# A change to a kernel

A Trainium2 kernel in Tile. Each change is traced through the code before it is run; then its result is given, and at the end why.

## The inputs

From the reference program:

~~~python
D_MODEL = 1024
BATCH = 1
SEQ = 256
DEPTH = 1
HEAD_DIM = 64
MIX_WIDTH = D_MODEL
ATT_HEADS = 8
GDN_HEADS = 8
ATT_WIDTH = ATT_HEADS * HEAD_DIM
GDN_WIDTH = GDN_HEADS * HEAD_DIM
MOBA_BLOCK = 256
MOBA_TOPK = 3
MOBA_QCHUNK = 32
GDN_CHUNK = 64
CONV_WIDTH = 4
D_FF = 4 * D_MODEL
REL_BUCKETS = 32
REL_MAX_EXACT = 16
REL_MAX_DIST = 128
EPS = 1e-6
IN_SIZES = [ATT_WIDTH, ATT_WIDTH, ATT_WIDTH, 3 * GDN_WIDTH, GDN_WIDTH, GDN_HEADS, GDN_HEADS]
IN_COLS = sum(IN_SIZES)
CONV_WIDTH_2 = D_MODEL
CONV_K = 3
RET_HEADS = 4
RET_QK_DIM = D_MODEL // RET_HEADS
RET_V_DIM = 2 * RET_QK_DIM
RET_QK = RET_HEADS * RET_QK_DIM
RET_V = RET_HEADS * RET_V_DIM
CHUNK = 128
ROPE_BASE = 10000.0
D_FF_2 = -(-8 * D_MODEL // (3 * 256)) * 256
IN_SIZES_2 = (CONV_WIDTH_2, CONV_WIDTH_2, CONV_WIDTH_2, RET_QK, RET_QK, RET_V, RET_V, D_MODEL, D_MODEL)
N_IN = sum(IN_SIZES_2)
_drawn_inputs = setup_inputs
def setup_inputs(seed=0):
    out = dict(first_inputs(seed))
    for name, value in second_inputs(seed + 1).items():
        if name != "x":
            out[name + "_2"] = value
    return out
def setup_inputs(seed=0):
    import zlib
    import numpy as np
    out = dict(_drawn_inputs(seed))
    spreads = {}
    factors = {'g_ret_2': 6.306, 'g_ffn_2': 3.732}
    for name, (base, spread) in spreads.items():
        noise = np.random.default_rng([zlib.crc32(name.encode()), seed]).standard_normal(out[name].shape)
        drawn = base * np.exp(spread * noise) if base else spread * noise
        out[name] = __import__('jax').numpy.asarray(drawn.astype(out[name].dtype))
    for name, factor in factors.items():
        out[name] = (out[name] * factor).astype(out[name].dtype)
    return out
~~~

## The kernel

This version passes the check below.

~~~python
import math
from contextlib import ExitStack, contextmanager
import numpy as np
import concourse.bass as bass
import concourse.tile as tile
from concourse import mybir
from concourse._compat import with_exitstack
from concourse.masks import make_identity
F32 = mybir.dt.float32
F32R = mybir.dt.float32r
AF = mybir.ActivationFunctionType
ALU = mybir.AluOpType
AX = mybir.AxisListType
PSUM = bass.MemoryType.PSUM
S = 256
D = 1024
NH = 8
EPS = 1e-6
NEG = -1e30
FF1 = 4096
FF2 = 2816
GATE_H = ("sq", "sq", "xh", None, "ln")
GATE_L = ("xs", "xs", "xl", None, "g")
TAIL = 4
GMAJ = (0, 1)
FILL = (10, 2, 0.6, 1.3)
BANKS = {"mm": 3, "sd": 3, "at": 2}
SLOTS = {"t": 24, "g": 22, "j": 2, "n": 4, "h": 5, "k": 8}
def shape_constants():
    p = np.arange(128)
    i, c = p % 64, p // 64
    j = np.arange(64)
    f32 = np.float32
    items = {}
    freqs = f32(10000.0) ** (-np.arange(0, 256, 2, dtype=f32) / f32(256))
    ang = np.arange(S, dtype=f32)[None, :] * freqs[:, None].astype(f32)
    items["cos"] = np.cos(ang)
    items["sin"] = np.sin(ang)
    items["tri"] = i[:, None] <= j[None, :]
    items["ones_bd"] = c[:, None] == c[None, :]
    items["ntri"] = -1.0 * ((c[:, None] == c[None, :]) & (p[:, None] <= p[None, :]))
    items["aft"] = (c[:, None] == c[None, :]) & (p[:, None] > p[None, :])
    for s in (16, 32):
        items[f"lev{s}"] = (
            (i[:, None] // (2 * s) == j[None, :] // (2 * s))
            & (i[:, None] % (2 * s) >= s)
            & (j[None, :] % (2 * s) < s)
        )
    items["eye16"] = np.tile((np.arange(16)[:, None] == np.arange(16)[None, :]).reshape(1, 256), (128, 1))
    n = np.arange(S)
    m = np.arange(2)[None, :, None] * 128 + p[:, None, None]
    items["dpos"] = np.maximum(n[None, None, :] - m, 0).reshape(128, -1)
    items["dneg"] = np.maximum(m - n[None, None, :], 0).reshape(128, -1)
    items["rmask"] = (i[:, None] // 16) == np.arange(4)[None, :]
    items["chunk"] = c[:, None] == np.arange(2)[None, :]
    d = np.arange(256)
    big = 16 + (np.log(np.maximum(d, 1).astype(f32) / f32(16)) / f32(math.log(8.0)) * f32(16)).astype(np.int32)
    bucket = np.where(d < 16, d, np.minimum(big, 31))
    hot = np.zeros((128, 256))
    hot[:32] = np.arange(32)[:, None] == bucket[None, :]
    items["hot"] = hot
    order = ("tri", "ones_bd", "ntri", "aft", "chunk", "rmask", "lev16", "lev32", "eye16", "hot",
             "cos", "sin", "dpos", "dneg")
    offs, cols, o = {}, [], 0
    for k in order:
        v = items[k]
        w = v.shape[1]
        if o % 512 + w > 512 or k == "cos":
            cols.append(np.zeros((128, -o % 512), f32))
            o += -o % 512
        offs[k] = (o, w)
        cols.append(v.astype(f32))
        o += w
    return np.ascontiguousarray(np.concatenate(cols, axis=1)), offs
CONST, COFF = shape_constants()
NMIX = COFF["cos"][0] // 512
@with_exitstack
def body(ctx: ExitStack, tc: tile.TileContext, I: dict, cst: bass.AP, out: bass.AP, dbg=None):
    nc = tc.nc
    P = 128
    def dump(name, ap):
        if dbg is not None:
            dbg(name, ap)
    const = ctx.enter_context(tc.tile_pool(name="const", bufs=1))
    wpool = ctx.enter_context(tc.tile_pool(name="wpool", bufs=1))
    xpool = ctx.enter_context(tc.tile_pool(name="xpool", bufs=1))
    small = ctx.enter_context(tc.tile_pool(name="small", bufs=3))
    psum = ctx.enter_context(tc.tile_pool(name="psum", bufs=1, space=PSUM))
    dram = ctx.enter_context(tc.tile_pool(name="dram", bufs=1, space=bass.MemoryType.DRAM))
    uid = [0]
    def nm(s):
        uid[0] += 1
        return f"{s}_{uid[0]}"
    def T2(name, dt=F32, shape=None, tag="t"):
        return xpool.tile(shape or [P, 512], dt, tag=tag, name=nm(name), bufs=SLOTS[tag])
    def G2(name, dt=F32, shape=None):
        return T2(name, dt, shape, "g")
    def T1(name, tag="h"):
        return xpool.tile([P, 256], F32, tag=tag, name=nm(name), bufs=SLOTS[tag])
    def sm(name, n):
        return small.tile([P, n], F32, tag=f"{name}{n}", name=nm(name))
    def bank(tag):
        return psum.tile([P, 512], F32, tag=tag, name=nm(tag), bufs=BANKS[tag])
    def mmps():
        return bank("mm")
    def sdps():
        return bank("sd")
    def atps():
        return bank("at")
    def act(o, i, f, **kw):
        nc.scalar.activation(o, i, f, **kw)
    def tt(o, a, b, op, eng=None):
        (eng or nc.vector).tensor_tensor(o, a, b, op=op)
    def stt(o, a, s, b, op0, op1):
        nc.vector.scalar_tensor_tensor(o, a, s, b, op0=op0, op1=op1)
    MUL, ADD, SUB, MAX = ALU.mult, ALU.add, ALU.subtract, ALU.max
    x = xpool.tile([P, 2, D], F32, tag="x", name="x")
    xin = I["x"][0].rearrange("(t p) d -> p t d", p=P)
    for t in range(2):
        for gs in (slice(0, 512), slice(512, D)):
            nc.sync.dma_start(x[:, t, gs], xin[:, t, gs])
    last, started = {}, []
    @contextmanager
    def after(what):
        if what in last:
            with tc.issue_after(last[what].ins):
                yield
        else:
            yield
    def row_bcast(name, eng=None):
        a = I[name]
        h = [xpool.tile([P, 512], F32, tag="wb", name=nm("wb"), bufs=4) for _ in range(2)]
        with after("pow"):
            for i in range(2):
                (eng or nc.gpsimd).dma_start(h[i], bass.AP(tensor=a.tensor, offset=a.offset + i * 512,
                                                           ap=[[0, P], [1, 512]]))
        return h
    wb_pre = row_bcast("pre_mix_norm", nc.scalar)
    ident = const.tile([P, P], F32, name="ident")
    make_identity(nc, ident)
    neghalf = const.tile([P, 32], F32, name="neghalf")
    nc.gpsimd.memset(neghalf, -0.5)
    ones = const.tile([P, P], F32, name="ones")
    nc.gpsimd.memset(ones, 1.0)
    zero = const.tile([P, 256], F32, name="zero")
    nc.gpsimd.memset(zero, 0.0)
    act(zero[:, 0:1], zero[:, 0:1], AF.Square)
    CT = {}
    def load_consts(first, n):
        for i in range(first, first + n):
            CT[i] = T2("cs")
            with after("pow"):
                nc.gpsimd.dma_start(CT[i], cst[:, i * 512:(i + 1) * 512])
    def C(name):
        o, w = COFF[name]
        return CT[o // 512][:, o % 512:o % 512 + w]
    def load_w(w, k0, nk, c0, ncol):
        raw = wpool.tile([P, nk, ncol], F32, tag="raw", name=nm("raw"), bufs=3)
        nc.sync.dma_start(raw, w[k0 * P:(k0 + nk) * P, c0:c0 + ncol].rearrange("(k p) n -> p k n", p=P))
        H = wpool.tile([P, nk, ncol], F32R, tag="wh", name=nm("wh"), bufs=6)
        L = wpool.tile([P, nk, ncol], F32R, tag="wl", name=nm("wl"), bufs=6)
        n = len(started)
        started.append(1)
        with after(GATE_H[n] if n < len(GATE_H) else None):
            act(H, raw, AF.Copy)
        with after(GATE_L[n] if n < len(GATE_L) else None):
            tt(L, raw, H.bitcast(F32), SUB)
        return H, L
    def mm(o, a, b, start=True, stop=True):
        nc.tensor.matmul(o, a, b, start=start, stop=stop)
    def mm3(o, lh, ll, rh, rl, start, stop):
        mm(o, lh, rh, start, False)
        mm(o, lh, rl, False, False)
        mm(o, ll, rh, False, stop)
    class Chan:
        def __init__(self, n, name, tags="tt"):
            self.h, self.l = [], []
            self.grow(n, name, tags)
        def grow(self, n, name, tags):
            self.h += [T2(name + "h", F32R, [P, 2, S], tags[0]) for _ in range(n // 2)]
            self.l += [T2(name + "l", F32R, [P, 2, S], tags[1]) for _ in range(n // 2)]
        def at(self, k, t=None):
            s = slice(0, S) if t is None else slice(t * P, (t + 1) * P)
            return self.h[k // 2][:, k % 2, s], self.l[k // 2][:, k % 2, s]
    def gemm_tok_steps(w, c0, X, evac):
        ps = [mmps() for _ in range(2)]
        for q in range(4):
            H, L = load_w(w, 2 * q, 2, c0, 512)
            for t in range(2):
                for k in range(2):
                    kk = 2 * q + k
                    mm3(ps[t], *X.at(kk, t), H[:, k, :], L[:, k, :], kk == 0, kk == 7)
            if q == 3:
                for t in range(2):
                    evac(t, ps[t])
            yield 2.6
    def gemm_ch_steps(w, c0, X, evac):
        ps = mmps()
        for f in range(2):
            H, L = load_w(w, 0, 8, c0 + f * P, P)
            o = ps[:, f * 256:(f + 1) * 256]
            for k in range(8):
                XH, XL = X.at(k)
                mm(o, H[:, k, :], XH, k == 0, False)
                mm(o, H[:, k, :], XL, False, False)
                mm(o, L[:, k, :], XH, False, k == 7)
            if f == 1:
                evac(ps)
            yield 2.6
    def gemm_tok(*a):
        for _ in gemm_tok_steps(*a):
            pass
    def gemm_ch(*a):
        for _ in gemm_ch_steps(*a):
            pass
    class GemmK:
        def __init__(self, w, nk):
            self.w, self.nk, self.k, self.ps, self.held = w, nk, 0, None, {}
        def load(self, kk):
            if self.ps is None:
                self.ps = [[mmps(), mmps()], [mmps(), atps()]]
            if kk not in self.held:
                self.held[kk] = load_w(self.w, kk, 1, 0, D)
            return self.held[kk]
        def use(self, X, kk, t, g):
            H, L = self.load(kk)
            gs = slice(g * 512, (g + 1) * 512)
            mm3(self.ps[t][g], *X.at(kk, t), H[:, 0, gs], L[:, 0, gs], kk == 0, kk == self.nk - 1)
        def step(self, X):
            for t in range(2):
                for g in range(2):
                    self.use(X, self.k, t, g)
            self.k += 1
        def finish(self, X, tail=((0, TAIL), (1, TAIL))):
            while self.k < self.nk - sum(c for t, c in tail if t == 0):
                self.step(X)
            at = [self.k, self.k]
            for n, (t, c) in enumerate(tail):
                ks = range(at[t], at[t] + c)
                at[t] += c
                if at[t] == self.nk and t in GMAJ:
                    for kk in ks:
                        self.load(kk)
                    for g in range(2):
                        for kk in ks:
                            self.use(X, kk, t, g)
                else:
                    for kk in ks:
                        for g in range(2):
                            self.use(X, kk, t, g)
            return self.ps
    def gemm_k(w, nk, X, *a):
        return GemmK(w, nk).finish(X, *a)
    def gemm_head(groups, X):
        ps = [[None] * 2 for _ in groups]
        def use(gr, q, t, H, L):
            if q == 0:
                ps[gr][t] = atps() if (gr, t) == (0, 1) else mmps()
            for k in range(2):
                kk = 2 * q + k
                mm3(ps[gr][t], *X.at(kk, t), H[:, k, :], L[:, k, :], kk == 0, kk == 7)
            if q == 3:
                groups[gr][2](t, ps[gr][t])
        chunks = [(gr, q) for gr in range(2) for q in range(4)]
        for part in (chunks[:6], chunks[6:]):
            W = [load_w(groups[gr][0], 2 * q, 2, groups[gr][1], 512) for gr, q in part]
            for t in range(2):
                for (gr, q), hl in zip(part, W):
                    use(gr, q, t, *hl)
    def rstd(o, ss, n, dim):
        ms = sm("ms", n)
        nc.vector.tensor_scalar(ms, ss, 1.0 / dim, EPS, op0=MUL, op1=ADD)
        tt(o, ms, neghalf[:, :n], ALU.pow, nc.gpsimd)
    def split_T(ps, X, k0, t, scale=None):
        for j in range(2):
            v = ps[:, j * 256:(j + 1) * 256].rearrange("p (k n) -> p k n", k=2)
            hv = X.h[k0 // 2 + j][:, :, t * P:(t + 1) * P]
            lv = X.l[k0 // 2 + j][:, :, t * P:(t + 1) * P]
            if scale is None:
                last["xh"] = nc.scalar.activation(hv, v, AF.Copy)
                last["xl"] = nc.vector.tensor_tensor(lv, v, hv.bitcast(F32), op=SUB)
            else:
                act(hv, v, AF.Copy, scale=scale)
                stt(lv, v, scale, hv.bitcast(F32), MUL, SUB)
    GS = [slice(0, 512), slice(512, D)]
    def rms_of(srcs):
        ss = sm("ss", 2)
        for i in range(2):
            last["sq"] = nc.scalar.activation(T2("junk", tag="j"), srcs[i], AF.Square, scale=1.0 / 32, accum_out=ss[:, i:i + 1])
        ms, r = sm("ms", 1), sm("r", 1)
        stt(ms, ss[:, 0:1], EPS, ss[:, 1:2], ADD, ADD)
        last["pow"] = nc.gpsimd.tensor_tensor(r, ms, neghalf[:, :1], op=ALU.pow)
        return r
    def rms_row(xt, wb):
        r = rms_of([xt[:, gs] for gs in GS])
        xs = [T2("xs", tag="n") for _ in range(2)]
        for i in range(2):
            tt(xs[i], xt[:, GS[i]], wb[i], MUL)
        for i in range(2):
            last["xs"] = nc.vector.tensor_scalar(xs[i], xs[i], r, None, op0=MUL)
        return xs
    def rms_T(xt, wb, X, t):
        for i, xs in enumerate(rms_row(xt, wb)):
            ps = atps() if i else sdps()
            for k in range(4):
                nc.tensor.transpose(ps[:, k * P:(k + 1) * P], xs[:, k * P:(k + 1) * P], ident)
            split_T(ps, X, 4 * i, t)
    def post_norm_add(ps, wb, xt):
        r = rms_of(ps)
        tmp = [T2("pw", tag="n") for _ in range(2)]
        for i in range(2):
            tt(tmp[i], ps[i], wb[i], MUL)
        for i in range(2):
            stt(xt[:, GS[i]], tmp[i], r, xt[:, GS[i]], MUL, ADD)
    X = Chan(8, "xT")
    for t in range(2):
        rms_T(x[:, t, :], wb_pre, X, t)
    load_consts(0, 1)
    rows = const.tile([P, P], F32, name="rows")
    nc.gpsimd.memset(rows, 0.0)
    gnw_ = I["gdn_norm_w"]
    with after("pow"):
        nc.gpsimd.dma_start(rows[0:48, :], I["conv_w"][0].rearrange("j (f p) -> (j f) p", p=P))
        nc.gpsimd.dma_start(rows[48:72, :], I["w_conv_2"][0].rearrange("j (f p) -> (j f) p", p=P))
        nc.gpsimd.dma_start(rows[72:88, :], I["g_ret_2"][0].rearrange("(f p) -> f p", p=P))
        nc.gpsimd.dma_start(rows[88:89, :], bass.AP(tensor=gnw_.tensor, offset=gnw_.offset, ap=[[0, 2], [1, 64]]))
    chan = const.tile([P, P], F32, name="chan")
    tap1 = lambda j, f: chan[:, j * 12 + f:j * 12 + f + 1]
    tap2 = lambda j, f: chan[:, 48 + j * 8 + f:49 + j * 8 + f]
    gret = lambda f: chan[:, 72 + f:73 + f]
    gnw = chan[:, 88:89]
    def head_scalars(names):
        h = const.tile([P, 8 * 2 if names[0] == "A_log" else 8], F32, name=nm("hs"))
        w = h.shape[1] // 2
        with after("pow"):
            for i, n in enumerate(names):
                a = I[n]
                nc.gpsimd.dma_start(h[:, i * w:(i + 1) * w], bass.AP(tensor=a.tensor, offset=a.offset, ap=[[0, P], [1, w]]))
        return h
    hs = head_scalars(("A_log", "dt_bias"))
    load_consts(1, NMIX - 1)
    def log1p_exp_neg_abs(src, n):
        a, u, w, l, d, rw = (sm("lp" + c, n) for c in "auwldr")
        act(a, src, AF.Abs)
        act(u, a, AF.Exp, scale=-1.0)
        nc.vector.tensor_scalar(w, u, 1.0, None, op0=ADD)
        last["ln"] = nc.scalar.activation(l, w, AF.Ln)
        stt(d, w, -1.0, u, ADD, SUB)
        nc.vector.reciprocal(rw, w)
        tt(d, d, rw, MUL)
        tt(l, l, d, SUB)
        return l
    w_in = I["w_in"][0]
    def h8(ap):
        return ap.rearrange("p (h d) -> p h d", h=8)
    def a4(ap):
        return ap.rearrange("p (a n) -> p a n", a=4)
    def hb(ap):
        return ap[:, :, None].to_broadcast([P, 8, 64])
    def cb(name):
        return C(name)[:, None, :].to_broadcast([P, 8, 64])
    def pe(ap, e):
        return ap.rearrange("p (a e d) -> p a e d", a=4, e=2)[:, :, e, :]
    Y, Z, V = [None] * 6, [None] * 2, [None] * 2
    QT, KT = [None] * 2, [None] * 2
    BIAS, LG, PT = {}, {}, {}
    mix = Chan(0, "mix")
    def qkv(i):
        def conv_evac(ps):
            acc = T2("acc", tag="j")
            y = T2("y", tag="n")
            for j in range(2):
                f = 2 * i + j
                xp = ps[:, j * S:(j + 1) * S]
                a = acc[:, j * S:(j + 1) * S]
                act(a, xp, AF.Copy, scale=tap1(3, f))
                for tap, sh in ((2, 1), (1, 2), (0, 3)):
                    stt(a[:, sh:], xp[:, :S - sh], tap1(tap, f), a[:, sh:], MUL, ADD)
            act(y, acc, AF.Silu)
            Y[i] = y.rearrange("p (j n) -> p j n", j=2)
            dump(f"y{i}", y)
        yield from gemm_ch_steps(w_in, 1536 + 256 * i, X, conv_evac)
    def att_in(i):
        def qk_evac(ps):
            s_ = T2("aqk")
            act(s_, ps, AF.Copy)
            (QT if i < 2 else KT)[i % 2] = s_.rearrange("p (a n) -> p a n", a=2)
        yield from gemm_ch_steps(w_in, 256 * i, X, qk_evac)
    def z_in():
        def z_evac(t, ps):
            Z[t] = T2("z")
            act(Z[t], ps, AF.Silu)
        yield from gemm_tok_steps(w_in, 3072, X, z_evac)
    def v_in():
        def v_evac(t, ps):
            V[t] = T2("av")
            act(V[t], ps, AF.Copy)
        yield from gemm_tok_steps(w_in, 1024, X, v_evac)
    vd = dram.tile([8, 512], F32, name="vd")
    def bias_in():
        relT = const.tile([32, 8], F32, name="relT")
        with after("pow"):
            nc.gpsimd.dma_start(relT, I["rel_bias"].rearrange("h b -> b h"))
        vps = sdps()
        mm(vps[:8, :256], relT, C("hot")[:32, :])
        vec = T2("vec", tag="j")
        nc.gpsimd.memset(vec, NEG)
        nc.vector.tensor_copy(vec[:8, 127:383], vps[:8, :256])
        nc.gpsimd.dma_start(vd, vec[:8, :])
    def bias_tile(a, e):
        v = vd[:, :]
        b = T2("bias")
        nc.gpsimd.dma_start(b, bass.AP(tensor=v.tensor, offset=v.offset + (4 * a + e) * 512,
                                       ap=[[1, P], [1024, 2], [1, 256]]))
        BIAS[a, e] = b.rearrange("p (a k) -> p a k", a=2)[:, :, ::-1]
    def logits(a, e):
        er = slice(e * 64, (e + 1) * 64)
        pl0, pl1 = atps(), atps()
        for j in range(2):
            q_, k_ = QT[a][er, j, :], KT[a][er, j, :]
            mm(pl0[:, j * P:(j + 1) * P], q_[:, 0:P], k_[:, 0:P])
            mm(pl1[:, j * S:(j + 1) * S], q_[:, P:S], k_)
        bs = BIAS[a, e]
        lg0, lg1 = T1("lg0", "k"), T2("lg1")
        l0 = lg0.rearrange("p (j k) -> p j k", j=2)
        l1 = lg1.rearrange("p (j k) -> p j k", j=2)
        stt(l0, pl0[:, 0:S].rearrange("p (j k) -> p j k", j=2), 0.125, bs[:, :, P:S], MUL, ADD)
        stt(l1, pl1.rearrange("p (j k) -> p j k", j=2), 0.125, bs, MUL, ADD)
        nm_, sm_, rs_ = sm("nmx", 4), sm("sme", 4), sm("rse", 4)
        nc.vector.tensor_reduce(nm_[:, 0:2], l0, axis=AX.X, op=MAX, negate=True)
        nc.vector.tensor_reduce(nm_[:, 2:4], l1, axis=AX.X, op=MAX, negate=True)
        for j in range(2):
            act(l0[:, j, :], l0[:, j, :], AF.Exp, bias=nm_[:, j:j + 1], accum_out=sm_[:, j:j + 1])
            act(l1[:, j, :], l1[:, j, :], AF.Exp, bias=nm_[:, 2 + j:3 + j], accum_out=sm_[:, 2 + j:3 + j])
        nc.vector.reciprocal(rs_, sm_)
        for j in range(2):
            nc.vector.tensor_scalar(l0[:, j, :], l0[:, j, :], rs_[:, j:j + 1], None, op0=MUL)
            nc.vector.tensor_scalar(l1[:, j, :], l1[:, j, :], rs_[:, 2 + j:3 + j], None, op0=MUL)
        LG[a, e] = l0, l1
        yield 1.3
    def probs_T(a, e):
        l0, l1 = LG[a, e]
        pt0, pt1 = T2("pt0"), T1("pt1", "k")
        pp, pp1 = atps(), atps()
        for j in range(2):
            nc.tensor.transpose(pp[:, j * S:j * S + P], l0[:, j, :], ident)
            nc.tensor.transpose(pp[:, j * S + P:(j + 1) * S], l1[:, j, 0:P], ident)
            nc.tensor.transpose(pp1[:, j * P:(j + 1) * P], l1[:, j, P:S], ident)
        act(pt0, pp, AF.Copy)
        act(pt1, pp1[:, 0:S], AF.Copy)
        PT[a, e] = pt0.rearrange("p (j n) -> p j n", j=2), pt1.rearrange("p (j n) -> p j n", j=2)
        yield 0.7
    def att_out(a):
        mix.grow(2, "mix", "tt")
        po = atps()
        for j in range(2):
            for e in range(2):
                er = slice(e * 64, (e + 1) * 64)
                h = 2 * (2 * a + j) + e
                hc = slice(h * 64, (h + 1) * 64)
                mm(po[er, j * S:(j + 1) * S], V[0][:, hc], PT[a, e][0][:, j, :], True, False)
                mm(po[er, j * S + P:(j + 1) * S], V[1][:, hc], PT[a, e][1][:, j, :], False, True)
        act(mix.h[a], po.rearrange("p (j n) -> p j n", j=2), AF.Copy)
        tt(mix.l[a], po.rearrange("p (j n) -> p j n", j=2), mix.h[a].bitcast(F32), SUB)
        dump(f"oatt{a}", mix.h[a].bitcast(F32).rearrange("p j n -> p (j n)"))
        yield 2.0
    def fill():
        yield from qkv(2)
        yield from qkv(3)
        yield "k"
        yield from qkv(0)
        bias_in()
        yield from qkv(1)
        yield "q"
        yield from qkv(4)
        yield from qkv(5)
        yield "v"
        bias_tile(0, 0)
        yield from att_in(0)
        yield from att_in(2)
        yield from logits(0, 0)
        bias_tile(0, 1)
        yield from att_in(1)
        yield from logits(0, 1)
        bias_tile(1, 0)
        yield from z_in()
        yield "z"
        yield from probs_T(0, 0)
        yield from att_in(3)
        yield from logits(1, 0)
        bias_tile(1, 1)
        yield from probs_T(0, 1)
        yield from v_in()
        yield from logits(1, 1)
        yield from att_out(0)
        yield from probs_T(1, 0)
        yield from w_out_steps(2)
        yield from probs_T(1, 1)
        yield from att_out(1)
    side, passed = fill(), set()
    def go(what):
        while what not in passed if isinstance(what, str) else what > 0:
            c = next(side, None)
            if c is None:
                return
            if isinstance(c, str):
                passed.add(c)
            elif not isinstance(what, str):
                what -= c
    wout = GemmK(I["w_out"][0], 8)
    def w_out_steps(upto):
        while wout.k < upto:
            wout.step(mix)
            yield 2.6
    H, L = load_w(w_in, 0, 8, 3584, 16)
    pab = sdps()
    for k in range(8):
        XH, XL = X.at(k)
        mm(pab[:16, :S], H[:, k, :], XH, k == 0, False)
        mm(pab[:16, :S], H[:, k, :], XL, False, False)
        last["pab"] = nc.tensor.matmul(pab[:16, :S], L[:, k, :], XH, start=False, stop=k == 7)
    abT = T1("abT")
    last["ab"] = nc.vector.tensor_copy(abT[:16, :S], pab[:16, :S])
    go(0.1)
    with after("pab"):
        pc = sdps()
        nc.tensor.transpose(pc[:, :P], rows, ident)
    nc.vector.tensor_copy(chan, pc[:, :P])
    pab2 = sdps()
    for t in range(2):
        nc.tensor.transpose(pab2[:, t * 16:(t + 1) * 16], abT[:16, t * P:(t + 1) * P], ident[:16, :16])
    ab = sm("ab", 32)
    nc.vector.tensor_copy(ab, pab2[:, :32])
    ab = ab.rearrange("p (t c) -> p t c", t=2)
    nA = sm("nA", 8)
    with after("xh"):
        act(nA, hs[:, 0:8], AF.Exp)
    xa = sm("xa", 16)
    tt(xa.rearrange("p (t h) -> p t h", t=2), ab[:, :, 0:8], hs[:, None, 8:16].to_broadcast([P, 2, 8]), ADD)
    beta = sm("beta", 16)
    act(beta.rearrange("p (t h) -> p t h", t=2), ab[:, :, 8:16], AF.Exp, scale=-1.0)
    nc.vector.tensor_scalar(beta, beta, 1.0, None, op0=ADD)
    nc.vector.reciprocal(beta, beta)
    sp = log1p_exp_neg_abs(xa, 16)
    stt(sp, xa, 0.0, sp, MAX, ADD)
    g = sm("g", 16)
    last["g"] = nc.vector.scalar_tensor_tensor(
        g.rearrange("p (t h) -> p t h", t=2), sp.rearrange("p (t h) -> p t h", t=2), -1.0,
        nA[:, None, :].to_broadcast([P, 2, 8]), op0=MUL, op1=MUL)
    dump("g", g)
    dump("beta", beta)
    go(4)
    def tile_h(ap, t):
        return ap[:, t * 8:(t + 1) * 8]
    R1 = [G2("R1") for _ in range(2)]
    for t in range(2):
        tt(h8(R1[t]), hb(tile_h(g, t)), cb("tri"), MUL)
    gm = sm("gm", 32)
    tt(gm.rearrange("p (t c h) -> p t c h", t=2, c=2),
       g.rearrange("p (t h) -> p t h", t=2)[:, :, None, :].to_broadcast([P, 2, 2, 8]),
       C("chunk")[:, None, :, None].to_broadcast([P, 2, 2, 8]), MUL)
    EU, EB, EA = [], [], []
    for t in range(2):
        px = sdps()
        mm(px, C("ones_bd"), R1[t], True, False)
        mm(h8(px), C("ntri"), hb(tile_h(g, t)), False, True)
        ea = G2("ea")
        act(ea, px, AF.Abs)
        EA.append(ea)
    pg = sdps()
    mm(pg[:, 0:16], C("ntri"), g)
    mm(pg[:, 16:32], C("aft"), g)
    mm(pg[:, 32:64], ones, gm)
    for t in range(2):
        ee = G2("ee")
        act(ee, EA[t], AF.Exp, scale=-1.0)
        eb = G2("eb")
        tt(h8(eb), h8(ee), hb(tile_h(beta, t)), MUL, nc.gpsimd)
        eu = G2("eu")
        tt(h8(eu), h8(ee), cb("tri"), MUL, nc.gpsimd)
        EU.append(eu)
        EB.append(eb)
        dump(f"eu{t}", eu)
    EC, ER, GL, FB = sm("ec", 16), sm("er", 16), sm("gl", 32), sm("fb", 16)
    act(EC, pg[:, 0:16], AF.Exp, scale=-1.0)
    act(ER, pg[:, 16:32], AF.Exp)
    act(GL, pg[:, 32:64], AF.Exp)
    tt(FB, beta, EC, MUL)
    go(4)
    def tok_major(i0, t):
        ps = sdps()
        for f in range(4):
            nc.tensor.transpose(ps[:, f * P:(f + 1) * P], Y[i0 + f // 2][:, f % 2, t * P:(t + 1) * P], ident)
        return ps
    def inv_norm(p_, name):
        sq = G2("sq")
        act(sq, p_, AF.Square)
        ss = sm("ss" + name, 8)
        nc.vector.tensor_reduce(ss, h8(sq), axis=AX.X, op=ADD)
        r = sm("rn" + name, 8)
        rstd(r, ss, 8, 1.0)
        return r
    def turned(src):
        ps = sdps()
        for a in range(4):
            nc.tensor.transpose(ps[:, a * P:(a + 1) * P], src[:, a * P:(a + 1) * P], ident)
        return ps
    def pair_products(kt, rt, out, scale):
        ga = sdps(), sdps()
        for c in range(2):
            cr = slice(c * 64, (c + 1) * 64)
            for a in range(4):
                for e in range(2):
                    er = slice(e * 64, (e + 1) * 64)
                    mm(ga[e][cr, a * 64:(a + 1) * 64], a4(kt)[er, a, cr], a4(rt)[er, a, cr])
        for e in range(2):
            tt(pe(out, e), a4(ga[e][:, 0:256]), pe(scale, e), MUL)
    UN, BS = 64 * 65, 16 * 65
    md, td, ud = (dram.tile([128, BS], F32, name=n) for n in ("md", "td", "ud"))
    def in_units(d, t, c):
        d = d[:, :]
        return bass.AP(tensor=d.tensor, offset=d.offset + (16 * t + c) * UN, ap=[[64, 64], [2 * UN, 8], [1, 64]])
    def in_blocks(d):
        d = d[:, :]
        return bass.AP(tensor=d.tensor, offset=d.offset, ap=[[BS, P], [64, 16], [1, 16]])
    go("k")
    KBE, KD, KT_, MM, BL = [], [], [], [], []
    for d in (td, ud):
        with after("g"):
            nc.gpsimd.dma_start(d[:, :].rearrange("p (r n) -> p r n", r=5),
                                zero[:, None, :208].to_broadcast([P, 5, 208]))
    go(1)
    pk = [tok_major(2, t) for t in range(2)]
    rk = [inv_norm(pk[t], "k") for t in range(2)]
    go(2.6)
    kn = [G2("kn") for t in range(2)]
    for t in range(2):
        tt(h8(kn[t]), h8(pk[t]), hb(rk[t]), MUL)
    for t in range(2):
        kt = G2("kt")
        act(kt, turned(kn[t]), AF.Copy)
        KT_.append(kt)
    go(2.6)
    for t in range(2):
        m = G2("m")
        pair_products(KT_[t], KT_[t], m, EB[t])
        MM.append(m)
        for c in range(2):
            nc.sync.dma_start(in_units(md, t, c), h8(m)[c * 64:(c + 1) * 64])
        dump(f"kn{t}", kn[t])
        dump(f"m{t}", m)
    def units(ps, lhs, rhs):
        for h in range(8):
            for c in range(2):
                cr, hc = slice(c * 64, (c + 1) * 64), slice(h * 64, (h + 1) * 64)
                mm(ps[cr, hc], lhs(cr, hc), rhs(cr, hc))
    tb_, ub_, mb_, tmp_ = (T1(n) for n in ("tb", "ub", "mb", "tmpb"))
    tb, ub, mb, tmp = (z_.rearrange("p (i j) -> p i j", i=16) for z_ in (tb_, ub_, mb_, tmp_))
    nc.gpsimd.tensor_copy(tb_, C("eye16"))
    nc.sync.dma_start(mb, in_blocks(md))
    for j in range(15):
        n, w = 15 - j, j + 1
        tt(tmp[:, :n, :w], mb[:, j + 1:, j:j + 1].to_broadcast([P, n, w]),
           tb[:, j:j + 1, :w].to_broadcast([P, n, w]), MUL, nc.gpsimd)
        tt(tb[:, j + 1:, :w], tb[:, j + 1:, :w], tmp[:, :n, :w], SUB, nc.gpsimd)
    nc.gpsimd.tensor_copy(ub, tb.rearrange("p i j -> p j i"))
    nc.sync.dma_start(in_blocks(td), tb)
    nc.sync.dma_start(in_blocks(ud), ub)
    for t in range(2):
        kbe, kd = G2("kbe"), G2("kd")
        tt(h8(kbe), h8(kn[t]), hb(tile_h(FB, t)), MUL, nc.gpsimd)
        tt(h8(kd), h8(kn[t]), hb(tile_h(ER, t)), MUL, nc.gpsimd)
        KBE.append(kbe)
        KD.append(kd)
        bl = []
        for s in (16, 32):
            b = G2("b")
            tt(h8(b), h8(MM[t]), cb(f"lev{s}"), MUL, nc.gpsimd)
            bl.append(b)
        BL.append(bl)
    go("q")
    go(1)
    VB, AT, QDT = [], [], []
    pq = [tok_major(0, t) for t in range(2)]
    rq = [inv_norm(pq[t], "q") for t in range(2)]
    go(2.6)
    qn, qd = [G2("qn") for t in range(2)], [G2("qd") for t in range(2)]
    for t in range(2):
        fq, fqd = sm("fq", 8), sm("fqd", 8)
        nc.vector.tensor_scalar(fq, rq[t], 0.125, None, op0=MUL)
        tt(fqd, fq, tile_h(EC, t), MUL)
        tt(h8(qn[t]), h8(pq[t]), hb(fq), MUL)
        tt(h8(qd[t]), h8(pq[t]), hb(fqd), MUL)
        dump(f"qn{t}", qn[t])
    qt = []
    for t in range(2):
        qt.append(G2("qt"))
        act(qt[t], turned(qn[t]), AF.Copy)
        QDT.append(G2("qdt"))
        act(QDT[t], turned(qd[t]), AF.Copy)
    go(1.3)
    for t in range(2):
        at = G2("at")
        pair_products(KT_[t], qt[t], at, EU[t])
        AT.append(at)
        dump(f"at{t}", at)
    go("v")
    go(1)
    for t in range(2):
        vb = G2("vb")
        tt(h8(vb), h8(tok_major(4, t)), hb(beta[:, t * 8:(t + 1) * 8]), MUL)
        VB.append(vb)
    go(FILL[0])
    U, T = [None] * 2, [None] * 2
    for t in range(2):
        T[t], U[t] = G2("T"), G2("U")
        for d, o in ((ud, U[t]), (td, T[t])):
            for c in range(2):
                nc.sync.dma_start(h8(o)[c * 64:(c + 1) * 64], in_units(d, t, c))
        dump(f"u16{t}", U[t])
    go(FILL[1])
    for si, s in enumerate((16, 32)):
        q, pt = [None] * 2, [None] * 2
        for t in range(2):
            ps = sdps()
            b, u0 = BL[t][si], U[t]
            units(ps, lambda cr, hc: b[cr, hc], lambda cr, hc: u0[cr, hc])
            q[t] = G2("Q")
            act(q[t], ps, AF.Copy)
        go(FILL[2])
        tn = [None] * 2
        for t in range(2):
            qq, t0 = q[t], T[t]
            if s < 32:
                pt = sdps()
                units(pt, lambda cr, hc: qq[cr, hc], lambda cr, hc: t0[cr, hc])
                tn[t] = G2("T")
                tt(tn[t], t0, pt, SUB)
        for t in range(2):
            qq, t0, u0 = q[t], T[t], U[t]
            pu = sdps()
            units(pu, lambda cr, hc: t0[cr, hc], lambda cr, hc: qq[cr, hc])
            U[t] = G2("U")
            tt(U[t], u0, pu, SUB)
        T = tn
        go(FILL[2])
    for t in range(2):
        dump(f"u{t}", U[t])
    USB, WT = [], []
    for t in range(2):
        pu = sdps()
        units(pu, lambda cr, hc: U[t][cr, hc], lambda cr, hc: VB[t][cr, hc])
        us = G2("us")
        act(us, pu, AF.Copy)
        wt = G2("wt")
        for c in range(2):
            cr = slice(c * 64, (c + 1) * 64)
            pw = sdps()
            for h in range(8):
                hc = slice(h * 64, (h + 1) * 64)
                e, a = h % 2, h // 2
                mm(pw[e * 64:(e + 1) * 64, a * 64:(a + 1) * 64], KBE[t][cr, hc], U[t][cr, hc])
            act(wt[:, c * 256:(c + 1) * 256], pw[:, :256], AF.Copy)
        USB.append(us)
        WT.append(wt.rearrange("p (c a n) -> p c a n", c=2, a=4))
        dump(f"us{t}", us)
        dump(f"wt{t}", wt)
    go("z")
    mixg = Chan(4, "mixg", "gg")
    ST = [G2("st") for _ in range(2)]
    for s_ in ST:
        nc.gpsimd.memset(s_, 0.0)
    def gdn_out(t, po):
        sq = G2("sq")
        act(sq, po, AF.Square)
        ss = sm("oss", 8)
        nc.vector.tensor_reduce(ss, h8(sq), axis=AX.X, op=ADD)
        ro = sm("ro", 8)
        rstd(ro, ss, 8, 64)
        og = G2("og")
        tt(h8(og), h8(po), hb(ro), MUL)
        tt(og, og, Z[t], MUL)
        dump(f"og{t}", og)
        yield
        split_T(turned(og), mixg, 0, t, gnw)
        yield
    late = iter(())
    for t in range(2):
        po = sdps()
        vn = USB[t]
        for c in range(2):
            n = 2 * t + c
            cr = slice(c * 64, (c + 1) * 64)
            So, Sn = ST[(n + 1) % 2], ST[n % 2]
            if n > 0:
                pw = sdps()
                for a in range(4):
                    ac = slice(a * P, (a + 1) * P)
                    mm(pw[cr, ac], WT[t][:, c, a, :], So[:, ac])
                tt(vn[cr, :], vn[cr, :], pw[cr, :], SUB)
                go(FILL[3])
                next(late, None)
            if n < 3:
                pst = sdps()
                for a in range(4):
                    ac = slice(a * P, (a + 1) * P)
                    mm(pst[:, ac], KD[t][cr, ac], vn[cr, ac])
                for e in range(2):
                    er = slice(e * 64, (e + 1) * 64)
                    dv = lambda ap: ap[er, :].rearrange("p (a e d) -> p a e d", a=4, e=2)[:, :, e, :]
                    if n == 0:
                        nc.vector.tensor_copy(dv(Sn), dv(pst))
                    else:
                        glv = GL[er, t * 16 + c * 8:t * 16 + (c + 1) * 8].rearrange("p (a e) -> p a e", e=2)[:, :, e:e + 1]
                        tt(dv(Sn), dv(So), glv.to_broadcast([64, 4, 64]), MUL, nc.gpsimd)
                        tt(dv(Sn), dv(Sn), dv(pst), ADD)
            for a in range(4):
                ac = slice(a * P, (a + 1) * P)
                if n > 0:
                    mm(po[cr, ac], QDT[t][:, a * P + c * 64:a * P + (c + 1) * 64], So[:, ac], True, False)
                for e in range(2):
                    hc = slice((2 * a + e) * 64, (2 * a + e + 1) * 64)
                    mm(po[cr, hc], AT[t][cr, hc], vn[cr, hc], n == 0, n == 0 or e == 1)
            if n < 3:
                go(FILL[3])
                next(late, None)
        late = gdn_out(t, po)
    next(late)
    go(1e9)
    next(late)
    mix.h += mixg.h
    mix.l += mixg.l
    ps = wout.finish(mix)
    wb1, wb2 = row_bcast("post_mix_norm"), row_bcast("pre_mlp_norm")
    X = Chan(8, "xT")
    for t in range(2):
        post_norm_add(ps[t], wb1, x[:, t, :])
        rms_T(x[:, t, :], wb2, X, t)
    dump("x1", x[:, 0, :])
    hid = Chan(28, "hid", "gt")
    hid.grow(4, "hid", "gg")
    def up_tok(c):
        def evac(t, ps):
            r, hf = G2("relu"), G2("hf")
            act(r, ps, AF.Relu)
            stt(hf, ps, 0.0, r, MAX, MUL)
            split_T(turned(hf), hid, 4 * c, t)
        return I["w_up"][0], 512 * c, evac
    gemm_head([up_tok(0), up_tok(1)], X)
    for i in range(4, 16):
        def up_evac(ps, i=i):
            r, hf = G2("relu"), G2("hf")
            act(r, ps, AF.Relu)
            stt(hf, ps, 0.0, r, MAX, MUL)
            hv = hf.rearrange("p (j n) -> p j n", j=2)
            act(hid.h[i], hv, AF.Copy)
            tt(hid.l[i], hv, hid.h[i].bitcast(F32), SUB)
        gemm_ch(I["w_up"][0], 256 * i, X, up_evac)
    load_consts(NMIX, 3)
    dl = head_scalars(("dec_f_2", "dec_b_2"))
    lg = sm("lg", 8)
    lp = log1p_exp_neg_abs(dl, 8)
    stt(lg, dl, 0.0, lp, ALU.min, SUB)
    DEC = []
    for h in range(4):
        dd = T2("dec")
        nc.vector.tensor_scalar(dd, C("dneg"), lg[:, 4 + h:5 + h], None, op0=MUL)
        stt(dd, C("dpos"), lg[:, h:h + 1], dd, MUL, ADD)
        act(dd, dd, AF.Exp)
        DEC.append(dd)
    ps = gemm_k(I["w_down"][0], 32, hid)
    wb1, wb2 = row_bcast("post_mlp_norm"), row_bcast("g_mix_2")
    X = Chan(8, "xT")
    for t in range(2):
        post_norm_add(ps[t], wb1, x[:, t, :])
        rms_T(x[:, t, :], wb2, X, t)
    dump("x2", x[:, 0, :])
    w2 = I["w_in_2"][0]
    VH = [[None] * 4 for _ in range(2)]
    VL = [[None] * 4 for _ in range(2)]
    def v_in2(h):
        def evac(t, ps):
            VH[t][h], VL[t][h] = G2("vh", F32R), G2("vl", F32R)
            act(VH[t][h], ps, AF.Copy)
            tt(VL[t][h], ps, VH[t][h].bitcast(F32), SUB)
        return w2, 5120 + 512 * h, evac
    gemm_head([v_in2(0), v_in2(1)], X)
    def cos2(n):
        return C(n)[:, None, :].to_broadcast([P, 2, S])
    QR, KR = [], []
    for i in range(8):
        def rot_evac(ps, i=i):
            v = ps.rearrange("p (j n) -> p j n", j=2)
            a_, b_, r_ = T2("ra"), T2("rb"), G2("rot")
            av, bv, rv = (z_.rearrange("p (j n) -> p j n", j=2) for z_ in (a_, b_, r_))
            tt(av, v, cos2("cos"), MUL)
            tt(bv, v, cos2("sin"), MUL)
            tt(rv[:, 0, :], av[:, 0, :], bv[:, 1, :], SUB)
            tt(rv[:, 1, :], bv[:, 0, :], av[:, 1, :], ADD)
            (QR if i < 4 else KR).append(rv)
            dump(f"rot{i}", r_)
        gemm_ch(w2, 3072 + 256 * i, X, rot_evac)
    PH, PL = [], []
    for h in range(4):
        ps = sdps()
        for m in range(2):
            for k in range(2):
                mm(ps[:, m * S:(m + 1) * S], KR[h][:, k, m * P:(m + 1) * P], QR[h][:, k, :], k == 0, k == 1)
        pf, ph, pl = T2("pf"), T2("ph", F32R), T2("pl", F32R)
        stt(pf, ps, 0.0625, DEC[h], MUL, MUL)
        act(ph, pf, AF.Copy)
        tt(pl, pf, ph.bitcast(F32), SUB)
        PH.append(ph)
        PL.append(pl)
    for h in (2, 3):
        gemm_tok(*v_in2(h)[:2], X, v_in2(h)[2])
    RN = [[None] * 4 for _ in range(2)]
    for h in range(4):
        for t in range(2):
            ps = sdps()
            for m in range(2):
                o = m * S + t * P
                mm3(ps, PH[h][:, o:o + P], PL[h][:, o:o + P], VH[m][h], VL[m][h], m == 0, m == 1)
            st = sm("bst", 6)
            nc.vector.bn_stats(out=st, in_=ps)
            mv = sm("bmv", 2)
            nc.vector.bn_aggr(out=mv, in_=st)
            r, nb = sm("lnr", 1), sm("lnb", 1)
            rstd(r, mv[:, 1:2], 1, 1.0)
            stt(nb, mv[:, 0:1], -1.0, r, MUL, MUL)
            RN[t][h] = T2("rn")
            act(RN[t][h], ps, AF.Identity, scale=r, bias=nb)
            dump(f"rn{t}{h}", RN[t][h])
    for h in range(4):
        def sw_evac(t, ps, h=h):
            s_ = G2("sw")
            act(s_, ps, AF.Silu)
            tt(RN[t][h], RN[t][h], s_, MUL)
        gemm_tok(w2, 7168 + 512 * h, X, sw_evac)
    yr = Chan(16, "yr", "tg")
    for h in range(4):
        for j in range(2):
            ps = sdps()
            for i in range(2):
                f = 2 * j + i
                for t in range(2):
                    nc.tensor.transpose(ps[:, i * S + t * P:i * S + (t + 1) * P],
                                        RN[t][h][:, f * P:(f + 1) * P], ident)
            for i in range(2):
                f = 4 * h + 2 * j + i
                v = ps[:, i * S:(i + 1) * S]
                hv, lv = yr.at(f)
                act(hv, v, AF.Copy, scale=gret(f))
                stt(lv, v, gret(f), hv.bitcast(F32), MUL, SUB)
    cv = Chan(8, "cv")
    for i in range(4):
        xc = G2("xc")
        gemm_ch(w2, 256 * i, X, lambda ps: act(xc, ps, AF.Copy))
        u = xpool.tile([P, 2, S + 2], F32, tag="cu", name=nm("cu"), bufs=2)
        with after("pow"):
            nc.gpsimd.memset(u, 0.0)
        xv = xc.rearrange("p (j n) -> p j n", j=2)
        gemm_ch(w2, 2048 + 256 * i, X,
                lambda ps: tt(u[:, :, 1:S + 1], ps.rearrange("p (j n) -> p j n", j=2), xv, MUL))
        acc = G2("cacc")
        for j in range(2):
            f = 2 * i + j
            a = acc[:, j * S:(j + 1) * S]
            nc.vector.tensor_scalar(a, u[:, j, 0:S], tap2(0, f), None, op0=MUL)
            for tap in (1, 2):
                stt(a, u[:, j, tap:tap + S], tap2(tap, f), a, MUL, ADD)
        def gb_evac(ps, i=i, acc=acc):
            yf = G2("cy")
            tt(yf, ps, acc, MUL)
            yv = yf.rearrange("p (j n) -> p j n", j=2)
            act(cv.h[i], yv, AF.Copy)
            tt(cv.l[i], yv, cv.h[i].bitcast(F32), SUB)
            dump(f"cy{i}", yf)
        gemm_ch(w2, 1024 + 256 * i, X, gb_evac)
    GT = [[None] * 4 for _ in range(2)]
    for i in range(4):
        def gate_evac(t, ps, i=i):
            GT[t][i] = G2("gt")
            act(GT[t][i], ps, AF.Tanh, scale=0.5)
        gemm_tok(w2, 9216 + 512 * i, X, gate_evac)
    ps = gemm_k(I["w_a_out_2"][0], 8, cv)
    MA = [[None] * 2 for _ in range(2)]
    for t in range(2):
        for i in range(2):
            MA[t][i] = T2("ma", tag="n")
            stt(MA[t][i], GT[t][i], 1.0, ps[t][i], ADD, MUL)
    ps = gemm_k(I["w_r_out_2"][0], 16, yr)
    mg = Chan(8, "mg")
    for t in range(2):
        for i in range(2):
            mr = G2("mr")
            stt(mr, GT[t][2 + i], 1.0, ps[t][i], ADD, MUL)
            tt(mr, mr, MA[t][i], ADD)
            pt = sdps()
            for k in range(4):
                nc.tensor.transpose(pt[:, k * P:(k + 1) * P], mr[:, k * P:(k + 1) * P], ident)
            split_T(pt, mg, 4 * i, t, 0.5)
    ps = gemm_k(I["w_o_2"][0], 8, mg, ((0, 6), (1, 2), (0, 2), (1, 6)))
    wb1, wb2 = row_bcast("g_ffn_2"), row_bcast("g_final_2")
    X = Chan(8, "xT")
    for t in range(2):
        for i in range(2):
            gs = slice(i * 512, (i + 1) * 512)
            tt(x[:, t, gs], ps[t][i], x[:, t, gs], ADD)
        rms_T(x[:, t, :], wb1, X, t)
    dump("x3", x[:, 0, :])
    hid = Chan(22, "hid", "gt")
    SG = [None] * 2
    def gate_tok(t, ps):
        SG[t] = G2("sg")
        act(SG[t], ps, AF.Silu)
    def ff_tok(t, ps):
        hf = G2("hf")
        tt(hf, ps, SG[t], MUL)
        split_T(turned(hf), hid, 0, t)
    gemm_head([(I["w_ff_gate_2"][0], 0, gate_tok), (I["w_ff_up_2"][0], 0, ff_tok)], X)
    for i in range(2, 11):
        sg = G2("sg")
        gemm_ch(I["w_ff_gate_2"][0], 256 * i, X, lambda ps: act(sg, ps, AF.Silu))
        def ff_evac(ps, i=i, sg=sg):
            hf = G2("hf")
            tt(hf, ps, sg, MUL)
            hv = hf.rearrange("p (j n) -> p j n", j=2)
            act(hid.h[i], hv, AF.Copy)
            tt(hid.l[i], hv, hid.h[i].bitcast(F32), SUB)
        gemm_ch(I["w_ff_up_2"][0], 256 * i, X, ff_evac)
    ps = gemm_k(I["w_ff_down_2"][0], 22, hid)
    for t in range(2):
        for i in range(2):
            gs = slice(i * 512, (i + 1) * 512)
            tt(x[:, t, gs], ps[t][i], x[:, t, gs], ADD)
        for i, xs in enumerate(rms_row(x[:, t, :], wb2)):
            nc.sync.dma_start(out[0, t * P:(t + 1) * P, GS[i]], xs)
_INS = [
    "x", "w_in", "w_out", "conv_w", "A_log", "dt_bias", "gdn_norm_w", "rel_bias", "pre_mix_norm", "post_mix_norm",
    "pre_mlp_norm", "post_mlp_norm", "w_up", "w_down", "g_mix_2", "w_in_2", "w_conv_2", "dec_f_2", "dec_b_2",
    "g_ret_2", "w_a_out_2", "w_r_out_2", "w_o_2", "g_ffn_2", "w_ff_gate_2", "w_ff_up_2", "w_ff_down_2", "g_final_2",
]
_OUTS = [((1, 256, 1024), "float32")]
def kernel(**inputs):
    import numpy as _np
    import concourse.bacc as _bacc
    import concourse.tile as _tile
    from concourse import mybir as _mybir
    from concourse.bass_utils import run_bass_kernel_spmd as _run
    nc = _bacc.Bacc("TRN2", target_bir_lowering=False, num_devices=1)
    arrays, args = {}, {}
    for name in _INS:
        a = _np.ascontiguousarray(inputs[name])
        arrays[f"in_{name}_dram"] = a
        args[name] = nc.dram_tensor(f"in_{name}_dram", a.shape, _mybir.dt.from_np(a.dtype), kind="ExternalInput").ap()
    arrays["in_const_dram"] = CONST
    cst = nc.dram_tensor("in_const_dram", CONST.shape, F32, kind="ExternalInput").ap()
    outs = [
        nc.dram_tensor(f"out_{i}_dram", shape, _mybir.dt.from_np(_np.dtype(dtype)), kind="ExternalOutput").ap()
        for i, (shape, dtype) in enumerate(_OUTS)
    ]
    with _tile.TileContext(nc) as tc:
        body(tc, args, cst, outs[0])
    r = _run(nc, [arrays], core_ids=[0])
    got = tuple(r.results[0][f"out_{i}_dram"] for i in range(len(_OUTS)))
    return got[0]
~~~

## The check

Each version is built for the chip and then run in the instruction-level simulator with its race detector on. The run must end, and the outputs must be finite and agree with the reference within bounds. A version can fail by a data race, a semaphore race, a deadlock, NaN or inf, wrong values, a read of memory that it has not written, or a refusal by the build. The simulator fills memory that was never written with NaN and refuses most reads of bytes that still belong to an earlier tile. Tile gives a tile its slot at its first write; tiles of one tag take their slots in the order in which the code first writes them, while other ready work may be reordered; a deadlock over slots is found when the kernel is built. The race detector takes semaphore waits and drains, with what follows from them, as order. Queue order serves between TensorE's matmuls and transposes, except in the row-tile case below; on another engine it does not order a compute instruction's write after an earlier compute instruction's read, whatever the distance. It also counts as data races, when nothing orders them, two engines on one PSUM bank and 32-partition quadrant, reads included; two matmuls from different row tiles of one tiling mode into one bank and quadrant; and two Pool instructions in which different Q7 cores both read or both write the same 16 partitions, the cores being counted from each operand's start partition. A wait on an engine's compute instruction covers its earlier compute instructions. Most reads of SBUF or PSUM bytes last written under another tensor's name are refused, padding included.

## Change 1, to the kernel above

~~~diff
--- before.py
+++ after.py
@@ -19,8 +19,9 @@
 NEG = -1e30
 FF1 = 4096
 FF2 = 2816
-GATE_H = ("sq", "sq", "xh", None, "ln")
-GATE_L = ("xs", "xs", "xl", None, "g")
+GATE_H = ("sq", "sq", "sq", "xh", "xh")
+GATE_L = ("xs", "xs", "xs", "xl", "xl")
+FILL0 = (2.6, 2.6, 2.6)
 TAIL = 4
 GMAJ = (0, 1)
 FILL = (10, 2, 0.6, 1.3)
@@ -300,7 +301,9 @@
             last["xs"] = nc.vector.tensor_scalar(xs[i], xs[i], r, None, op0=MUL)
         return xs
     def rms_T(xt, wb, X, t):
-        for i, xs in enumerate(rms_row(xt, wb)):
+        row_T(rms_row(xt, wb), X, t)
+    def row_T(row, X, t):
+        for i, xs in enumerate(row):
             ps = atps() if i else sdps()
             for k in range(4):
                 nc.tensor.transpose(ps[:, k * P:(k + 1) * P], xs[:, k * P:(k + 1) * P], ident)
@@ -312,10 +315,11 @@
             tt(tmp[i], ps[i], wb[i], MUL)
         for i in range(2):
             stt(xt[:, GS[i]], tmp[i], r, xt[:, GS[i]], MUL, ADD)
+    xr = [rms_row(x[:, t, :], wb_pre) for t in range(2)]
+    load_consts(0, 1)
     X = Chan(8, "xT")
     for t in range(2):
-        rms_T(x[:, t, :], wb_pre, X, t)
-    load_consts(0, 1)
+        row_T(xr[t], X, t)
     rows = const.tile([P, P], F32, name="rows")
     nc.gpsimd.memset(rows, 0.0)
     gnw_ = I["gdn_norm_w"]
@@ -512,6 +516,11 @@
         while wout.k < upto:
             wout.step(mix)
             yield 2.6
+    go(2.6)
+    pc = sdps()
+    nc.tensor.transpose(pc[:, :P], rows, ident)
+    nc.vector.tensor_copy(chan, pc[:, :P])
+    go(2.6)
     H, L = load_w(w_in, 0, 8, 3584, 16)
     pab = sdps()
     for k in range(8):
@@ -519,13 +528,9 @@
         mm(pab[:16, :S], H[:, k, :], XH, k == 0, False)
         mm(pab[:16, :S], H[:, k, :], XL, False, False)
         last["pab"] = nc.tensor.matmul(pab[:16, :S], L[:, k, :], XH, start=False, stop=k == 7)
+    go("k")
     abT = T1("abT")
     last["ab"] = nc.vector.tensor_copy(abT[:16, :S], pab[:16, :S])
-    go(0.1)
-    with after("pab"):
-        pc = sdps()
-        nc.tensor.transpose(pc[:, :P], rows, ident)
-    nc.vector.tensor_copy(chan, pc[:, :P])
     pab2 = sdps()
     for t in range(2):
         nc.tensor.transpose(pab2[:, t * 16:(t + 1) * 16], abT[:16, t * P:(t + 1) * P], ident[:16, :16])
@@ -549,7 +554,6 @@
         nA[:, None, :].to_broadcast([P, 2, 8]), op0=MUL, op1=MUL)
     dump("g", g)
     dump("beta", beta)
-    go(4)
     def tile_h(ap, t):
         return ap[:, t * 8:(t + 1) * 8]
     R1 = [G2("R1") for _ in range(2)]
@@ -571,22 +575,7 @@
     mm(pg[:, 0:16], C("ntri"), g)
     mm(pg[:, 16:32], C("aft"), g)
     mm(pg[:, 32:64], ones, gm)
-    for t in range(2):
-        ee = G2("ee")
-        act(ee, EA[t], AF.Exp, scale=-1.0)
-        eb = G2("eb")
-        tt(h8(eb), h8(ee), hb(tile_h(beta, t)), MUL, nc.gpsimd)
-        eu = G2("eu")
-        tt(h8(eu), h8(ee), cb("tri"), MUL, nc.gpsimd)
-        EU.append(eu)
-        EB.append(eb)
-        dump(f"eu{t}", eu)
-    EC, ER, GL, FB = sm("ec", 16), sm("er", 16), sm("gl", 32), sm("fb", 16)
-    act(EC, pg[:, 0:16], AF.Exp, scale=-1.0)
-    act(ER, pg[:, 16:32], AF.Exp)
-    act(GL, pg[:, 32:64], AF.Exp)
-    tt(FB, beta, EC, MUL)
-    go(4)
+    go(FILL0[0])
     def tok_major(i0, t):
         ps = sdps()
         for f in range(4):
@@ -623,7 +612,6 @@
     def in_blocks(d):
         d = d[:, :]
         return bass.AP(tensor=d.tensor, offset=d.offset, ap=[[BS, P], [64, 16], [1, 16]])
-    go("k")
     KBE, KD, KT_, MM, BL = [], [], [], [], []
     for d in (td, ud):
         with after("g"):
@@ -632,7 +620,7 @@
     go(1)
     pk = [tok_major(2, t) for t in range(2)]
     rk = [inv_norm(pk[t], "k") for t in range(2)]
-    go(2.6)
+    go(FILL0[1])
     kn = [G2("kn") for t in range(2)]
     for t in range(2):
         tt(h8(kn[t]), h8(pk[t]), hb(rk[t]), MUL)
@@ -640,7 +628,22 @@
         kt = G2("kt")
         act(kt, turned(kn[t]), AF.Copy)
         KT_.append(kt)
-    go(2.6)
+    for t in range(2):
+        ee = G2("ee")
+        act(ee, EA[t], AF.Exp, scale=-1.0)
+        eb = G2("eb")
+        tt(h8(eb), h8(ee), hb(tile_h(beta, t)), MUL, nc.gpsimd)
+        eu = G2("eu")
+        tt(h8(eu), h8(ee), cb("tri"), MUL, nc.gpsimd)
+        EU.append(eu)
+        EB.append(eb)
+        dump(f"eu{t}", eu)
+    EC, ER, GL, FB = sm("ec", 16), sm("er", 16), sm("gl", 32), sm("fb", 16)
+    act(EC, pg[:, 0:16], AF.Exp, scale=-1.0)
+    act(ER, pg[:, 16:32], AF.Exp)
+    act(GL, pg[:, 32:64], AF.Exp)
+    tt(FB, beta, EC, MUL)
+    go(FILL0[2])
     for t in range(2):
         m = G2("m")
         pair_products(KT_[t], KT_[t], m, EB[t])
~~~

### Trace

1. The diff, hunk by hunk.
- `GATE_H`/`GATE_L` get new names for loads 2 to 4; `FILL0` holds three 2.6 budgets.
- `rms_T` is split into `rms_row` and `row_T`.
- Both `rms_row` calls move ahead of `Chan` X: four `n` tiles, `j` junk tiles, `ss2`/`ms1`/`r1`. `load_consts(0, 1)` moves ahead of the transposes (tag `t`).
- `go(2.6)`, then the `rows` transpose into an `sd` bank and the copy to `chan`, then `go(2.6)`, all before the 16-column `load_w`. The old `after("pab")` transpose is removed.
- `go("k")` now comes between the `pab` matmuls and the `abT` copy (`sd`, tag `h`).
- Two `go(4)` and the later `go("k")` go; `go(FILL0[0])` follows `pg`.
- The `ee`/`eb`/`eu`, `EC`, `ER`, `GL`, `FB` block moves after `KT_` (tag `g`, bank `pg`).

2. Gates. `started` counts loads: load 0 is qkv(2) f=0, load 1 is qkv(2) f=1, load 2 is the 16-column one, loads 3 and 4 are qkv(3). `last["sq"]` and `last["xs"]` are set by `rms_row`; `last["xh"]` and `last["xl"]` by `split_T`. All four exist before `load_w` is first called. "sq" and "xh" are ScalarE instructions gating a ScalarE `act`; "xs" and "xl" are VectorE ones gating a VectorE `tt`. Each edge runs from an older instruction to a newer one, and no gated producer needs a weight tile, so no cycle forms.

3. Early rows. Tag `n` has 4 slots, and `xr` holds xs0 to xs3: exactly 4. The next `n` tile is `y` of qkv(2), first written after the eight X blocks of the code have been transposed. Do the transposes depend on `y`? No; they free the slots through `row_T`. `ss2`, `ms1` and `r1` need 2 of 3 buffers each. Junk has 2 slots and four uses, each released by its own Square. These close.

4. `load_consts(0, 1)`: CT0 takes one `t` slot before X's eight instead of after. The set of live `t` tiles is unchanged, under 24. `after("pow")` finds the second row's pow, on gpsimd, which issues the DMA. No dependence leads back to it.

5. Is `chan` written before its first reader is traced? The first `go(2.6)` takes `next(side)` once: qkv(2) f=0 yields 2.6, leaving 0, so the loop stops. `evac` runs only at f == 1. Then `transpose(pc[:, :P], rows, ident)` and `tensor_copy(chan, ...)` follow. `rows` was memset on all 128 partitions and filled at 0 to 88 by four DMAs traced earlier. The second `go(2.6)` runs f=1, and `conv_evac` reads `tap1` from a written `chan`. Nothing unwritten is read.

6. `pab` across `go("k")`. The generator gives qkv(3) f=0, f=1, then "k", where the loop ends. `bias_in`, the fill's `sdps` user, lies beyond it. So `pab` holds one `sd` bank while conv work uses `mm`. The `abT` copy then reads partitions 0 to 15, which the matmuls wrote. `Y[2]` and `Y[3]` exist before `tok_major(2, t)`, so the removed later `go("k")` loses nothing.

7. Fill position afterwards. `go(FILL0[0])`: qkv(0) f=0. `go(1)`: qkv(0) f=1. `go(FILL0[1])`: `bias_in`, then qkv(1) f=0. `go(FILL0[2])`: qkv(1) f=1. `go("q")` passes. Before the change, 0.1 gave qkv(2) f=0, 4 gave qkv(2) f=1 and qkv(3) f=0, the next 4 gave qkv(3) f=1, "k" and qkv(0) f=0, and `go(1)` gave qkv(0) f=1. The state at `pk` is the same. In tag `n`, Y2, Y3, Y0, Y1 fill 4 slots; Y4 comes after the `pk` transposes that free Y2.

8. Bank `pg` with its readers moved. `sd` has 3 slots. First-write order is `pg`, pk0, pk1, then `vps` from `bias_in` inside `go(FILL0[1])`, then turned(kn0), turned(kn1). At `vps` in code order, `pg` is unread (EC, ER, GL come later), and pk0, pk1 still await `tt(h8(kn[t]), h8(pk[t]), ...)`. Four banks are wanted from three. Is this a deadlock? `vps` waits for one release. pk0 is released by its Square and the kn0 multiply, which need `rk[0]` (VectorE reduce, gpsimd pow) and a `g` slot. `pg` is released by three `act` into fresh `ec16`, `er16`, `gl32` tiles. None of these reads `vps`, `vec` or `vd`, and none takes an `sd` slot; they are ready work, which may go ahead of the waiting matmul. Then `vps` gets a bank, and its copy frees it.

9. Can a second tag close the loop in step 8? `vec` is a `j` tile waiting on `vps`; the next `j` tile is qkv(1)'s acc, which no kn or EC needs. Tag `g` up to here, in order: R1 2, ea 2, sq 2, kn 2, kt 2, then ee/eb/eu 6, m 2: 18 in all, under 22, so no `g` tile waits at all before `m`. Turned tiles then need two banks while `pg` may hold the third: pk0 and pk1 are gone by then, so they fit. `pair_products` needs two banks at once and comes after the reads of `pg`. The suspicion ends with no cycle.

10. Later `g` tiles: kbe, kd and two b per t make 8, 26 in all. R1, ea, ee and sq are dead or dying through earlier-coded readers, so slots exist. EA stays unread longer, but its values are not overwritten: its slots are released only after the Exp.

11. `pg` data. Three complete single-matmul groups sit in columns 0:16, 16:32 and 32:64. By the Trainium skill's page on PSUM, `first_mm` clears bits and not data, so finished columns survive. No other tile shares the bank while `pg` is live, so the late reads meet no other engine's writes there.

12. Values. `EB` and `EU` are appended before `pair_products(..., EB[t])`; `EC` before `fqd`; `FB` and `ER` before kbe and kd; `GL` before the state loop. `beta` is final before its use. The Pool products `eb` and `eu` start at partition 0 in every operand, so the cores are aligned. The arithmetic is unchanged.

13. Weighing. No fault was found. The riskiest spot is `vps` wanting a fourth `sd` bank while `pg`, pk0 and pk1 await later-coded readers; the line that closes it is `tt(h8(kn[t]), h8(pk[t]), hb(rk[t]), MUL)`, which can run without `vps`. A deadlock found at build is the remaining possibility; the forecast is a pass.

Verdict before the run: it passes the check (chance of passing: 80 in 100).

### Result

The version passed the check.

## Why change 1 passed

A near version read memory that it had not written, or went out of bounds:

~~~text
RuntimeError: Attempt to read data for sbuf tensor chan_175 (id: 37) accessed memory that's uninitialized
~~~

From that version to this one:

~~~diff
--- before.py
+++ after.py
@@ -517,5 +517,9 @@
             wout.step(mix)
             yield 2.6
-    go(2 * 2.6)
+    go(2.6)
+    pc = sdps()
+    nc.tensor.transpose(pc[:, :P], rows, ident)
+    nc.vector.tensor_copy(chan, pc[:, :P])
+    go(2.6)
     H, L = load_w(w_in, 0, 8, 3584, 16)
     pab = sdps()
@@ -528,8 +532,4 @@
     abT = T1("abT")
     last["ab"] = nc.vector.tensor_copy(abT[:16, :S], pab[:16, :S])
-    with after("pab"):
-        pc = sdps()
-        nc.tensor.transpose(pc[:, :P], rows, ident)
-    nc.vector.tensor_copy(chan, pc[:, :P])
     pab2 = sdps()
     for t in range(2):
~~~

The easiest place to break is `chan`, which supplies `tap1(3, f)` to `conv_evac`. `gemm_ch_steps` calls `evac` only when `f == 1`, so the first 2.6 step of qkv(2) reads no tap and the second does. The new code puts one fill step on either side of the copy: `go(2.6)` takes f = 0, then `nc.tensor.transpose(pc[:, :P], rows, ident)` and `nc.vector.tensor_copy(chan, pc[:, :P])` write all 128 columns, then the second `go(2.6)` takes f = 1.

The near version had `go(2 * 2.6)` first and the copy after the `abT` copy. Its fill reached f = 1, so the scalar operand was traced before any write of `chan`. Tile can only order a read after a write already traced, hence "sbuf tensor chan_175 ... uninitialized". The message names the tensor but not the reader; the `tap1` read in qkv(2) is the likely one.

The kernel before the change was protected by `go(0.1)`, which took only f = 0 before the copy. The deciding rule, that code order fixes whether a read of a tile comes before or after a write of the same bytes, follows from the code and the message.

On a chip. No chip run of this version is shown, and a pass in the simulator leaves that open.

The trace in hindsight. The forecast was right. Step 5 decided it: it ran both `go(2.6)` calls by hand and found the `chan` copy between f = 0 and the `evac` at f = 1, which is the point the near version's message confirms. Step 3's "eight X blocks" holds for the eight 128-channel blocks of X, but each is transposed in two token halves: two `row_T` calls make 2 × 2 × 4 = 16 transposes, through four PSUM tiles. Its conclusion stands. The pass settles the open doubt of steps 8 and 9: `vps` wanting a fourth `sd` bank while `pg`, pk0 and pk1 are held gives no deadlock in the build.

To carry over. When a change moves budgeted calls of a generator around the one-time write of a table, count the steps each call takes and check that the write is traced before the first step whose evacuation reads the table.
